# Regrouping the S5 tensor-engine work (lag kernels, octet outputs, output transposes) over the tiles of the PE array, with a matching row order for the GLU weights

A Trainium2 kernel in raw Bass, reviewed for correctness before it was run.

## The reference

~~~python
import math
import jax, jax.numpy as jnp
from jax import lax
import numpy as np
D_MODEL = 1024
BATCH = 1
SEQ = 512
DEPTH = 2
N_A_LAYERS = DEPTH // 2
N_B_LAYERS = DEPTH - N_A_LAYERS
S5_GROUP = 16
S5_GROUPS = D_MODEL // S5_GROUP
S5_STATE = 64
DT_MIN = 1e-3
DT_MAX = 1e-1
LAMBDA_RE_MAX = -1e-4
HEAD_DIM = 64
N_Q_HEADS = D_MODEL // HEAD_DIM
N_KV_HEADS = 4
Q_PER_KV = N_Q_HEADS // N_KV_HEADS
WINDOW = 128
BLOCK = 128
D_FF = 4 * D_MODEL
NORM_EPS = 1e-5
kernel_name = "yoco_s5_swa_sink_hybrid"
def rmsnorm(x, g):
    x32 = x.astype(jnp.float32)
    y = x32 * lax.rsqrt(jnp.mean(x32 * x32, axis=-1, keepdims=True) + NORM_EPS)
    return (y * g.astype(jnp.float32)).astype(x.dtype)
def s5_mixer(u, a_re, a_im, log_dt, b_re, b_im, c_re, c_im, d_skip, w_glu, b_glu):
    bsz, seq, _ = u.shape
    f32 = jnp.float32
    u32 = u.astype(f32)
    ug = u32.reshape(bsz, seq, S5_GROUPS, S5_GROUP)
    lam = lax.complex(jnp.minimum(a_re.astype(f32), LAMBDA_RE_MAX), a_im.astype(f32))
    dt = jnp.exp(log_dt.astype(f32))[:, None]
    lam_bar = jnp.exp(lam * dt)
    b_c = lax.complex(b_re.astype(f32), b_im.astype(f32))
    b_bar = ((lam_bar - 1.0) / lam)[:, :, None] * b_c
    bu = lax.complex(jnp.einsum('blgc,gpc->blgp', ug, jnp.real(b_bar)),
                     jnp.einsum('blgc,gpc->blgp', ug, jnp.imag(b_bar)))
    a = jnp.broadcast_to(lam_bar[None, None], (1, seq, S5_GROUPS, S5_STATE))
    def combine(left, right):
        a_l, b_l = left
        a_r, b_r = right
        return a_r * a_l, a_r * b_l + b_r
    _, states = lax.associative_scan(combine, (a, bu), axis=1)
    y = (jnp.einsum('blgp,gcp->blgc', jnp.real(states), c_re.astype(f32))
         - jnp.einsum('blgp,gcp->blgc', jnp.imag(states), c_im.astype(f32)))
    y = y.reshape(bsz, seq, D_MODEL) + d_skip.astype(f32) * u32
    y = jax.nn.gelu(y).astype(u.dtype)
    z = y @ w_glu + b_glu
    val, gate = jnp.split(z, 2, axis=-1)
    return val * jax.nn.sigmoid(gate)
def shared_kv(h, g_kv, w_kv, b_kv):
    bsz, seq, _ = h.shape
    kv = rmsnorm(h, g_kv) @ w_kv + b_kv
    k, v = jnp.split(kv, 2, axis=-1)
    return (k.reshape(bsz, seq, N_KV_HEADS, HEAD_DIM),
            v.reshape(bsz, seq, N_KV_HEADS, HEAD_DIM))
def window_blocks(t, nb):
    bsz = t.shape[0]
    tb = t.reshape(bsz, nb, BLOCK, N_KV_HEADS, HEAD_DIM)
    prev = jnp.concatenate([jnp.zeros_like(tb[:, :1]), tb[:, :-1]], axis=1)
    return jnp.moveaxis(jnp.concatenate([prev, tb], axis=2), 1, 0)
def swa_sink_attention(hn, k, v, w_q, b_q, sinks, w_o, b_o):
    bsz, seq, _ = hn.shape
    nb = seq // BLOCK
    f32 = jnp.float32
    scale = 1.0 / math.sqrt(HEAD_DIM)
    q = (hn @ w_q + b_q).reshape(bsz, nb, BLOCK, N_KV_HEADS, Q_PER_KV, HEAD_DIM)
    q = jnp.moveaxis(q, 1, 0)
    kw = window_blocks(k, nb)
    vw = window_blocks(v, nb)
    qi = jnp.arange(BLOCK)[:, None]
    kj = jnp.arange(2 * BLOCK)[None, :]
    diff = qi + BLOCK - kj
    band = (diff >= 0) & (diff < WINDOW)
    sink = sinks.astype(f32).reshape(N_KV_HEADS, Q_PER_KV)[None, :, :, None]
    def block_fn(args):
        n, qb, kb, vb = args
        s = jnp.einsum('bqkgd,bskd->bkgqs', qb.astype(f32), kb.astype(f32)) * scale
        valid = band & ((n - 1) * BLOCK + kj >= 0)
        s = jnp.where(valid, s, -jnp.inf)
        m = jnp.maximum(jnp.max(s, axis=-1), sink)
        p = jnp.exp(s - m[..., None])
        denom = jnp.sum(p, axis=-1) + jnp.exp(sink - m)
        o = jnp.einsum('bkgqs,bskd->bqkgd', p / denom[..., None], vb.astype(f32))
        return o.astype(hn.dtype)
    o = lax.map(block_fn, (jnp.arange(nb), q, kw, vw))
    o = jnp.moveaxis(o, 0, 1).reshape(bsz, seq, N_Q_HEADS * HEAD_DIM)
    return o @ w_o + b_o
def sq_relu_mlp(h, w_in, w_out):
    return jnp.square(jax.nn.relu(h @ w_in)) @ w_out
def setup_inputs(seed: int = 0) -> dict:
    key = jax.random.key(seed)
    ks = jax.random.split(key, 26)
    f32 = jnp.float32
    nrm = lambda k, shape, s: jax.random.normal(k, shape, f32) * s
    G, P, GC, D = S5_GROUPS, S5_STATE, S5_GROUP, D_MODEL
    HQ = N_Q_HEADS * HEAD_DIM
    HKV = N_KV_HEADS * HEAD_DIM
    x = jax.random.normal(ks[0], (BATCH, SEQ, D), f32)
    norm_mix = 1.0 + nrm(ks[1], (DEPTH, D), 0.02)
    norm_mlp = 1.0 + nrm(ks[2], (DEPTH, D), 0.02)
    norm_kv = 1.0 + nrm(ks[3], (D,), 0.02)
    norm_final = 1.0 + nrm(ks[4], (D,), 0.02)
    s5_a_re = -0.5 + nrm(ks[5], (N_A_LAYERS, G, P), 0.01)
    s5_a_im = (jnp.pi * jnp.arange(P, dtype=f32))[None, None, :] + nrm(ks[6], (N_A_LAYERS, G, P), 0.01)
    s5_log_dt = jax.random.uniform(ks[7], (N_A_LAYERS, G), f32, math.log(DT_MIN), math.log(DT_MAX))
    s5_b_re = nrm(ks[8], (N_A_LAYERS, G, P, GC), (2.0 * GC) ** -0.5)
    s5_b_im = nrm(ks[9], (N_A_LAYERS, G, P, GC), (2.0 * GC) ** -0.5)
    s5_c_re = nrm(ks[10], (N_A_LAYERS, G, GC, P), P ** -0.5)
    s5_c_im = nrm(ks[11], (N_A_LAYERS, G, GC, P), P ** -0.5)
    s5_d = nrm(ks[12], (N_A_LAYERS, D), 1.0)
    s5_w_glu = nrm(ks[13], (N_A_LAYERS, D, 2 * D), D ** -0.5)
    s5_b_glu = nrm(ks[14], (N_A_LAYERS, 2 * D), 0.01)
    w_kv = nrm(ks[15], (D, 2 * HKV), D ** -0.5)
    b_kv = nrm(ks[16], (2 * HKV,), 0.01)
    w_q = nrm(ks[17], (N_B_LAYERS, D, HQ), D ** -0.5)
    b_q = nrm(ks[18], (N_B_LAYERS, HQ), 0.01)
    sinks = nrm(ks[19], (N_B_LAYERS, N_Q_HEADS), 0.5)
    w_o = nrm(ks[20], (N_B_LAYERS, HQ, D), HQ ** -0.5)
    b_o = nrm(ks[21], (N_B_LAYERS, D), 0.01)
    w_mlp_in = nrm(ks[22], (DEPTH, D, D_FF), D ** -0.5)
    w_mlp_out = nrm(ks[23], (DEPTH, D_FF, D), D_FF ** -0.5)
    return {"x": x, "norm_mix": norm_mix, "norm_mlp": norm_mlp, "norm_kv": norm_kv,
            "norm_final": norm_final, "s5_a_re": s5_a_re, "s5_a_im": s5_a_im,
            "s5_log_dt": s5_log_dt, "s5_b_re": s5_b_re, "s5_b_im": s5_b_im,
            "s5_c_re": s5_c_re, "s5_c_im": s5_c_im, "s5_d": s5_d, "s5_w_glu": s5_w_glu,
            "s5_b_glu": s5_b_glu, "w_kv": w_kv, "b_kv": b_kv, "w_q": w_q, "b_q": b_q,
            "sinks": sinks, "w_o": w_o, "b_o": b_o, "w_mlp_in": w_mlp_in,
            "w_mlp_out": w_mlp_out}
def reference(x, norm_mix, norm_mlp, norm_kv, norm_final, s5_a_re, s5_a_im, s5_log_dt,
              s5_b_re, s5_b_im, s5_c_re, s5_c_im, s5_d, s5_w_glu, s5_b_glu, w_kv, b_kv,
              w_q, b_q, sinks, w_o, b_o, w_mlp_in, w_mlp_out):
    h = x
    k = v = None
    for layer in range(DEPTH):
        if layer < N_A_LAYERS:
            hn = rmsnorm(h, norm_mix[layer])
            h = h + s5_mixer(hn, s5_a_re[layer], s5_a_im[layer], s5_log_dt[layer],
                             s5_b_re[layer], s5_b_im[layer], s5_c_re[layer], s5_c_im[layer],
                             s5_d[layer], s5_w_glu[layer], s5_b_glu[layer])
        else:
            if layer == N_A_LAYERS:
                k, v = shared_kv(h, norm_kv, w_kv, b_kv)
            bi = layer - N_A_LAYERS
            hn = rmsnorm(h, norm_mix[layer])
            h = h + swa_sink_attention(hn, k, v, w_q[bi], b_q[bi], sinks[bi], w_o[bi], b_o[bi])
        h = h + sq_relu_mlp(rmsnorm(h, norm_mlp[layer]), w_mlp_in[layer], w_mlp_out[layer])
    return rmsnorm(h, norm_final)
_drawn_inputs = setup_inputs
def setup_inputs(seed=0):
    import zlib
    import numpy as np
    out = dict(_drawn_inputs(seed))
    spreads = {}
    factors = {'norm_mix': 6.371,
     'norm_kv': 8.0,
     'norm_final': 8.074,
     's5_a_re': 64.0,
     's5_b_glu': 8.0,
     'b_kv': 46.775,
     'b_q': 8.0,
     'sinks': 64.0,
     'b_o': 46.278}
    for name, (base, spread) in spreads.items():
        noise = np.random.default_rng([zlib.crc32(name.encode()), seed]).standard_normal(out[name].shape)
        drawn = base * np.exp(spread * noise) if base else spread * noise
        out[name] = __import__('jax').numpy.asarray(drawn.astype(out[name].dtype))
    for name, factor in factors.items():
        out[name] = (out[name] * factor).astype(out[name].dtype)
    return out
~~~

## The kernel before

This version passed the check below.

Parts that the change does not touch are left out, as marked.

~~~python
from contextlib import ExitStack
import numpy as np
import concourse.bass as bass
from concourse import mybir
F32 = mybir.dt.float32
F32R = mybir.dt.float32r
ALU = mybir.AluOpType
ACT = mybir.ActivationFunctionType
AX = mybir.AxisListType
P = 128
D = 1024
L = 512
KT = D // P
FF = 4 * D
NB_FF = FF // D
EPS = 1e-5
J = 8
NK = L // J
C = 16
G = D // C
S = 64
GP = G // 2
OCT = 8
NO = G // OCT
OGP = OCT // 2
HD = 64
NQ = 16
NKV = 4
BLK = 128
NBLK = L // BLK
QUADS = 4
LAM_MAX = -1e-4
U_GLU = 0
U_MLP = (U_GLU + 2 * KT, U_GLU + 2 * KT + 2 * NB_FF * KT + 4 + 2 * KT)
U_KV = U_MLP[0] + 2 * NB_FF * KT
U_Q = U_KV + 4
U_O = U_Q + KT
NU = U_MLP[1] + 2 * NB_FF * KT
assert U_O + KT == U_MLP[1] and U_GLU == 0
PRM = {}
_at = 0
# ... lines 42 to 44 left out
N_PRM = _at
NPOW = J + 1
CST = {}
_at = 0
for _name, _n in (("same_step", P), ("ident", P), ("ones", P)):
    CST[_name] = (_at, _at + _n)
    _at += _n
N_CST = _at
LAM = {}
_at = 0
for _name, _n in (("a_re", GP), ("a_im", GP), ("log_dt", GP), ("pow", NPOW), ("chunk", NK)):
    LAM[_name] = (_at, _at + _n)
    _at += _n
N_LAM = _at
COL = {}
# ... lines 60 to 64 left out
N_COL = _at
H_MLP = (KT, KT + NB_FF * KT + KT)
H_O = KT + NB_FF * KT
SETUP_EXP, SETUP_PH, SETUP_L, SETUP_X, SETUP_MS = 4, 10, 23, 43, 47
SETUP_R8, SETUP_RSTD = 6, 10
T_DMA = 16 * J
H_FIRST = KT - 3
STAT_A = (1, 3, 4, 5)
TWO_PI = 6.283185
PI_ = 3.1415925
ROUND = 1.5 * 2.0 ** 23
def build(nc, panels, xu_d, x_d, lam_d, prm_d, dd_d, cst_d, mask_d, col_d, out_d):
    ctx = ExitStack()
    with ctx:
        def sb(name, shape, dt=F32, where=ctx):
            return where.enter_context(nc.sbuf_tensor(name, shape, dt))
        def sem(name):
            return ctx.enter_context(nc.semaphore(name))
        ps = ctx.enter_context(nc.psum_tensor("ps", [P, 8, 512], F32))
# ... lines 84 to 96 left out
        k_both = sb("k_both", [P, OGP, J, C], where=early)
        rs = sb("rs", [P, 2, OGP, NK], where=early)
        early.close()
        w_hi = sb("w_hi", [P, 4, D], F32R)
# ... lines 101 to 112 left out
        stat = ps[:, 7, :]
        phases = t1.rearrange("p (g k) -> p g k", k=NK)
        ph_round = rstd.rearrange("p (g k) -> p g k", k=NK)
        setup = ExitStack()
        small = sb("small", [P, 16, GP], where=setup)
# ... lines 118 to 122 left out
        x_im = sb("x_im", [P, GP, J], where=setup)
        squares = sb("squares", [P, 2, OCT * NK], where=setup)
        setup.close()
        s5 = ExitStack()
# ... lines 127 to 130 left out
        lam = sb("lam", [P, N_LAM], where=s5)
        xy = sb("xy", [P, G, NK], where=s5)
        prm = sb("prm", [P, N_PRM], where=s5)
        c_sum = sb("c_sum", [P, GP * C], where=s5)
        cosk = sb("cosk", [P, GP, NK], where=s5)
        sink_ = sb("sink_", [P, GP, NK], where=s5)
        decay = sb("decay", [P, GP, NK], where=s5)
        l_re = sb("l_re", [P, GP, NPOW], where=s5)
        l_sum = sb("l_sum", [P, GP, NPOW], where=s5)
        l_dif = sb("l_dif", [P, GP, NPOW], where=s5)
        x_dif = sb("x_dif", [P, GP, J], where=s5)
        rstd_u = sb("rstd_u", [P, 2, NK], where=s5)
        r8 = sb("r8", [P, GP], where=s5)
        turn8 = sb("turn8", [P, GP], where=s5)
# ... lines 145 to 150 left out
        toep = sb("toep", [P, 2, 4, 2, P], where=s5)
        st = sb("st", [P, 2, 2, OGP, NK + 1], where=s5)
        y_k = sb("y_k", [P, J, OGP * C], where=s5)
        dd = sb("dd", [P, 2, NO, 2, C], where=s5)
        s5.close()
        w_ri, k_out = (w_0, w_1, w_2), (k_even, k_odd)
        b_sum = prm[:, PRM["g"][0]:PRM["g"][1]]
        hid = sb("hid", [P, 2, 2, KT, L], F32R)
# ... lines 159 to 205 left out
        def wait(eng, s, value):
            if not (isinstance(value, int) and value <= 0):
                eng.wait_ge(s, value)
        def C_(name):
            a, b = CST[name]
            return cst[:, a:b]
        def LM(name):
            a, b = LAM[name]
            return lam[:, a:b]
        def COLS(name):
            a, b = COL[name]
            return col[:, a:b]
        def PR(name):
            a, b = PRM[name]
            return prm[:, a:b]
        def octet(t, o):
            return t[:, o * OGP * C:(o + 1) * OGP * C].rearrange("p (g c) -> p g c", c=C)
        def pairs_of(o):
            return slice(o * OGP, (o + 1) * OGP)
        t_ps = ps[:, 1, :].rearrange("p (n g) -> p n g", g=GP)
        ph_ps, mag_ps, lim_ps, sq_ps = (ps[:, b, 0:GP * NPOW].rearrange("p (g n) -> p g n", n=NPOW) for b in (0, 5, 7, 2))
        xa_ps = ps[:, 2, 0:GP * J].rearrange("p (g n) -> p g n", n=J)
        tanh_ps = ps[:, 4, 288:352].rearrange("p (n g) -> p n g", g=GP)
        xsum_ps, xre_ps = (ps[:, 5, a:a + GP * J].rearrange("p (g n) -> p g n", n=J) for a in (0, 256))
        ident, ones = C_("ident"), C_("ones")
        def window(n):
            return slice(BLK if n == 0 else 0, 2 * BLK)
        def halves_of(n):
            return (1,) if n == 0 else (0, 1)
        block = ctx.enter_context(nc.Block())
        @block.sync
        def _(sp):
            sp.dma_start(lam[:], lam_d).then_inc(s_lam, 16)
            sp.dma_start(prm[:], prm_d).then_inc(s_prm, 16)
            sp.dma_start(cst[:], cst_d).then_inc(s_cst, 16)
            sp.dma_start(dd[:], dd_d).then_inc(s_dd, 16)
            for c in range(4):
                part = slice(2 * c * OCT, (2 * c + 2) * OCT)
                sp.dma_start(xy[:, part, :], xu_d[:, part, :]).then_inc(s_xu[c], 16)
            sp.dma_start(col[:], col_d).then_inc(s_col, 16)
            for s in range(2):
# ... lines 247 to 274 left out
            for c in range(2):
                cols = slice(c * L // 2, (c + 1) * L // 2)
                for m in range(0, KT, 2):
                    wait(sp, out_t, KT * c + m + 2)
# ... lines 279 to 281 left out
        def _(pool):
# ... lines 283 to 292 left out
            def weights_sum(o):
                pool.wait_ge(w_part, 3 * o + 3)
                wait(pool, y_mm, o - 2)
                tt(w_ri[o % 3][:, 0], w_mul[:, 0], w_mul[:, 2], sub).then_inc(w_done, 1)
                tt(w_ri[o % 3][:, 1], w_mul[:, 1], w_mul[:, 0], sub).then_inc(w_done, 1)
            def project_im(o):
                wait(pool, p_done, 2 * o - 2)
                tt(k_im[:, o % 2], octet(PR("b_re"), o).unsqueeze(2).to_broadcast([P, OGP, J, C]),
                   x_dif[:, pairs_of(o), :].unsqueeze(3).to_broadcast([P, OGP, J, C]), mul).then_inc(k_part, 1)
            def inputs(o):
                part = xy[:, o * OCT:(o + 1) * OCT, :]
                tt(part, part, rstd_u[:, 0].unsqueeze(1).to_broadcast([P, OCT, NK]), mul).then_inc(u_done, 1)
            nc.gpsimd.memset(p_0[:], 0.0).then_inc(zeroed, 1)
            nc.gpsimd.memset(st[:], 0.0).then_inc(zeroed, 1)
            nc.gpsimd.memset(toep[:], 0.0).then_inc(zeroed, 1)
            nc.gpsimd.memset(decay[:, :, 0:1], 0.0).then_inc(zeroed, 1)
# ... lines 309 to 314 left out
            wait(pool, s_dd, 16)
            tt(dd[:, 0], dd[:, 0], dd[:, 1], mul).then_inc(setup_p, 1)
            wait(pool, setup_v, SETUP_L)
            weights_mul(0)
# ... lines 319 to 323 left out
            wait(pool, s_cst, 16)
            nc.gpsimd.tensor_scalar(minus[:], ident, -1.0, 0.0, mul, add).then_inc(negated, 1)
            project_im(1)
            weights_mul(1)
# ... lines 328 to 358 left out
        def _(a):
# ... lines 360 to 374 left out
            a.wait_ge(setup_a, SETUP_R8)
            act_fn(decay[:, :, 1:], r8[:].unsqueeze(2).to_broadcast([P, GP, NK - 1]), ACT.Copy).then_inc(decayed, 1)
            for o in range(NO):
                wait(a, s_xu[o // 2], 16)
                wait(a, sq_used, o - 1)
                act_fn(squares[:, o % 2, :], xy[:, o * OCT:(o + 1) * OCT, :].rearrange("p g k -> p (g k)"),
                       ACT.Square).then_inc(sq_ready, 1)
            wait(a, setup_v, SETUP_MS)
            act_fn(rstd_u[:, 0], rstd_u[:, 1], ACT.Sqrt).then_inc(setup_a, 1)
            def frame(c):
                wait(a, frame_v, 3 * c + 3)
                pairs = slice(8 * c, 8 * c + 8)
                act_fn(sink_[:, pairs], phases, ACT.Sin, scale=TWO_PI).then_inc(frame_a, 1)
                act_fn(cosk[:, pairs], phases, ACT.Sin, scale=PI_).then_inc(frame_a, 1)
# ... lines 389 to 392 left out
            def copy_p(o):
# ... lines 394 to 396 left out
                for e in range(2):
                    r = slice(64 * e, 64 * e + 64)
                    act_fn(p_0[r, :, :, e, 0:C], p_ri[r, o % 2, :, :, 0, :], ACT.Copy).then_inc(p_copied, 1)
            def evacuate_v(o):
# ... lines 401 to 409 left out
            def gelu(o):
                wait(a, y_mm, o + 1)
                wait(a, y_turned, o)
                act_fn(y_k.rearrange("p j (g c) -> p g j c", c=C), ps[:, 3, :].rearrange("p (g j c) -> p g j c", j=J, c=C),
                       ACT.Gelu_apprx_tanh).then_inc(gelu_done, 1)
            def y_to_hi(o):
# ... lines 416 to 465 left out
            def mlp(layer):
# ... lines 467 to 479 left out
                if layer:
                    for c in range(2):
                        for m in range(KT // 2, KT):
                            half_square(U0, c, m)
                            if c == 1 and m == KT // 2:
                                deviation(0)
                    deviation(1)
            def half_square(U0, c, m):
                cols = slice(c * L // 2, (c + 1) * L // 2)
                a.wait_ge(bank_free, 4 + U0 + KT // 2 * c + m + 1)
                a.wait_ge(sq_acc, 3 * (KT - 1) + (3 * c if m > KT // 2 + 1 else 0) + m - 2)
                act_fn(t2[:, m % 2, cols], h[:, m, cols], ACT.Square).then_inc(sq_tmp, 1)
            def deviation(c):
                cols = slice(c * L // 2, (c + 1) * L // 2)
                a.wait_ge(stat_mm, 4 + c)
                act_fn(rstd[:, cols], ps[:, 7, cols], ACT.Sqrt, scale=1.0 / D, bias=eps[:, 0:1]).then_inc(stat_a, 1)
# ... lines 496 to 499 left out
            def exps(Q):
                u, n, q = Q // NBLK, Q % NBLK, Q % 2
                a.wait_ge(m_step, 3 * Q + 3)
                at = slice(window(n).start, 2 * BLK + 1)
                for j in range(4):
                    act_fn(s_sb[:, q, j, at], s_sb[:, q, j, at], ACT.Exp, bias=negm[:, q, j:j + 1],
# ... lines 506 to 529 left out
        def _(v):
# ... lines 531 to 537 left out
            def in_sb(i):
                return small[:, i]
            def in_ps(i):
                return t_ps[:, i]
            def over_pow(t):
                return t.unsqueeze(2).to_broadcast([P, GP, NPOW])
            def over_j(t):
                return t.unsqueeze(2).to_broadcast([P, GP, J])
            nc.vector.memset(eps[:], EPS).then_inc(bank_free, 4)
            wait(v, s_lam, 16)
# ... lines 548 to 554 left out
            assert count[0] == SETUP_EXP
            link(ts(in_ps(2), in_ps(2), 1.0 / (2.0 * np.pi), None, mul))
            link(ts(in_sb(5), in_ps(2), ROUND, ROUND, add, sub))
            link(tt(in_ps(2), in_ps(2), in_sb(5), sub))
# ... lines 559 to 603 left out
            def products(o):
                return ps[:, 4 + 2 * (o % 2), :]
            def project_mul(o):
                wait(v, p_done, 2 * o)
# ... lines 608 to 614 left out
            def project_sum(o):
# ... lines 616 to 620 left out
                def row(t):
                    return t.rearrange("p g j c -> p (g j c)")
                tt(row(p_ri[:, q, 0]), products(o), row(k_both[:]), sub).then_inc(p_done, 1)
                tt(row(p_ri[:, q, 1]), products(o), row(k_im[:, q]), add).then_inc(p_done, 1)
            def mean_square():
                wait(v, sq_used, NO)
                link(nc.vector.tensor_reduce(rstd_u[:, 0], ps[:, 6, :].rearrange("p (g k) -> p k g", k=NK), AX.X, add))
                link(ts(rstd_u[:, 0], rstd_u[:, 0], 1.0 / D, EPS, mul, add))
                link(nc.vector.reciprocal(rstd_u[:, 1], rstd_u[:, 0]))
                assert count[0] == SETUP_MS
            def frame(c):
                pairs = slice(8 * c, 8 * c + 8)
                turned = products(c - 1).rearrange("p (g k) -> p g k", k=NK)
                wait(v, st_done, 2 * c)
                tt(turned, turn8[:, pairs].unsqueeze(2).to_broadcast([P, 8, NK]),
                   LM("chunk").unsqueeze(1).to_broadcast([P, 8, NK]), mul).then_inc(frame_v, 1)
                v.wait_ge(frame_v, 3 * c + 1)
                ts(ph_round, turned, ROUND, ROUND, add, sub).then_inc(frame_v, 1)
# ... lines 639 to 641 left out
            def run_states(o):
                q = o % 2
                cos = cosk[:, pairs_of(o), :].rearrange("p g k -> p (g k)").unsqueeze(1).to_broadcast([P, 2, OGP * NK])
                sin = sink_[:, pairs_of(o), :].rearrange("p g k -> p (g k)").unsqueeze(1).to_broadcast([P, 2, OGP * NK])
                r8_k = decay[:, pairs_of(o), :].rearrange("p g k -> p (g k)")
                b = ps[:, 4 + 2 * q, :].rearrange("p (r n) -> p r n", r=2)
# ... lines 648 to 668 left out
                def pairs(t):
                    return t.rearrange("p (g k) -> p g k", k=NK)
                tt(st[:, q, 0, :, 1:], pairs(b[:, 0]), rs[:, 1], sub).then_inc(st_done, 1)
                tt(st[:, q, 1, :, 1:], pairs(b[:, 1]), rs[:, 0], add).then_inc(st_done, 1)
            wait(v, setup_p, 4)
            project_mul(0)
# ... lines 675 to 688 left out
            def tile(t, m):
                return t[:, bass.ds(m, 1), :].rearrange("p a n -> p (a n)")
            def normed(norm, n_base, m, outs):
                for i, (g, dst) in enumerate(outs):
# ... lines 693 to 695 left out
                if m > 0:
                    v.wait_ge(sq_tmp, norm * KT + m + 1)
                    wait(v, sq_acc, norm * (KT - 1) + m - 1)
                    tt(acc[:] if m == KT - 1 else sq_sum, sq_sum, t2[:, m % 2, :], ALU.add).then_inc(sq_acc, 1)
            def inverse(n, cols=False):
                wait(v, stat_mm, n + 1)
                if cols:
# ... lines 703 to 723 left out
            def mlp(layer):
# ... lines 725 to 727 left out
                def hidden(b, par):
                    for m in range(KT):
                        U = base + m + (0 if isinstance(b, int) and b == 0 else 2 * KT * b - KT)
# ... lines 731 to 768 left out
                def half_output(c, m):
                    U0 = base + (2 * NB_FF - 1) * KT
                    cols = slice(c * L // 2, (c + 1) * L // 2)
                    v.wait_ge(unit_done, U0 + KT // 2 * c + m + 1)
                    tt(h[:, m, cols], ps[:, (m + shift) % 4, cols], h[:, m, cols], ALU.add).then_inc(bank_free, 1)
# ... lines 774 to 779 left out
                def scaled(c, tiles):
                    cols = slice(c * L // 2, (c + 1) * L // 2)
                    if tiles[0] == 0:
                        wait(v, stat_a, STAT_A[3] + c)
# ... lines 784 to 801 left out
            mlp(0)
            inverse(1, cols=True)
            wait(v, stat_a, STAT_A[1])
            for t in range(2):
# ... lines 806 to 856 left out
            def next_queries(Q):
                if Q % 2 == 0 and 2 + Q // 2 < KT:
                    queries(2 + Q // 2)
            skewed([(turned, 2), (denominators, 1), (maxima, 0), (o_low, 3), (next_queries, 0)])
            for m in range(KT):
                v.wait_ge(unit_done, U_O + 1 + m)
                stt(h[:, m, :], ps[:, (m + 2) % 4, :], COLS("b_o")[:, m:m + 1], h[:, m, :],
                    ALU.add, ALU.add).then_inc(bank_free, 1)
                v.wait_ge(bank_free, 4 + U_O + 1 + m)
                normed(2, 3 * KT + m, m, [("g_mlp1", act)])
                v.sem_inc(h_added, 1)
            mlp(1)
        @block.tensor
        def _(pe):
            mm, turn = nc.tensor.matmul, nc.tensor.transpose
            wait(pe, s_cst, 16)
            for o in range(NO):
                wait(pe, sq_ready, o + 1)
                mm(ps[:, 6, :], C_("same_step"), squares[:, o % 2, :], start=(o == 0), stop=(o == NO - 1)
                   ).then_inc(sq_used, 1)
            def fold(o):
                wait(pe, p_done, 2 * o + 2)
                wait(pe, v_evac, o)
                for ri in range(2):
                    for g in range(OGP):
                        last = turn(ps[:, ri, g * P:(g + 1) * P], p_ri[:, o % 2, ri, g].rearrange("p j c -> p (j c)"),
                                    ident)
                last.then_inc(t_mm, 1)
            def sums(o):
                q = o % 2
                wait(pe, v_evac, o + 1)
                wait(pe, u_done, o + 1)
                wait(pe, st_done, 2 * o - 2)
                for g in range(OGP):
                    for ri in range(2):
                        for e in range(2):
                            last = mm(ps[64 * e:64 * e + 64, 4 + 2 * q, (ri * OGP + g) * NK:(ri * OGP + g + 1) * NK],
                                      v_ri[:, q, ri, g, 64 * e:64 * e + 64], xy[:, o * OCT + 2 * g + e, :],
                                      start=True, stop=True)
                last.then_inc(b_mm, 1)
            def lags(o):
                wait(pe, w_done, 2 * o + 2)
                wait(pe, p_copied, 2 * o + 2)
                wait(pe, k_evac, 4 * o)
                if o == 0:
                    wait(pe, setup_p, 5)
                halves = (slice(0, 64), slice(64, P))
                for g2 in range(2):
                    for ri in range(2):
                        for half, r in enumerate(halves):
                            mm(ps[r, 2, g2 * P:(g2 + 1) * P], p_0[:, ri, 2 * half + g2].rearrange("p e c -> p (e c)"),
                               w_ri[o % 3][:, ri, 2 * half + g2, 0:J, :].rearrange("p j c -> p (j c)"),
                               start=(ri == 0), stop=False, skip_group_check=True)
                    for r in halves:
                        last = mm(ps[r, 2, g2 * P:g2 * P + C], ident[r, r], dd[r, 0, o, g2, :], start=False, stop=True,
                                  skip_group_check=True)
                last.then_inc(k_mm, 1)
            def outputs(o):
                q = o % 2
                wait(pe, gelu_done, o)
                wait(pe, t_in[q], T_DMA * (o // 2 + 1))
                for g in range(OGP):
                    for e in range(2):
                        mm(ps[64 * e:64 * e + 64, 3, g * P:(g + 1) * P], xy[:, o * OCT + 2 * g + e, :],
                           toep[:, q, 2 * (g // 2) + e, g % 2, :], start=(g == 0), stop=False, skip_group_check=True)
                wait(pe, st_done, 2 * o + 2)
                for g in range(OGP):
                    for ri in range(2):
                        for e in range(2):
                            r = slice(64 * e, 64 * e + 64)
                            last = mm(ps[r, 3, g * P:(g + 1) * P], st[r, q, ri, g, 0:NK],
                                      w_ri[o % 3][r, ri, g, 1:J + 1, :].rearrange("p j c -> p (j c)"), start=False,
                                      stop=(g == OGP - 1 and ri == 1), skip_group_check=True)
                last.then_inc(y_mm, 1)
            def turn_y(o):
                wait(pe, gelu_done, o + 1)
                wait(pe, y_lo, o)
                for j in range(J):
                    for e in range(2):
                        r = slice(64 * e, 64 * e + 64)
                        last = mm(ps[r, 7, j * NK:(j + 1) * NK], y_k[r, j, :], ident[r, r], start=(j == 0), stop=False,
                                  skip_group_check=True)
                last.then_inc(y_turned, 1)
            def rest_y(o):
                wait(pe, negated, 1)
                wait(pe, y_hi, o + 1)
                mm(ps[:, 7, :], minus[:], hid[:, 0, 0, o, :], start=False, stop=True,
                   skip_group_check=True).then_inc(y_rest, 1)
            def paired(U, s, x, ready, tiles=range(KT), shift=0):
                if tiles[0] == 0:
                    pe.wait_ge(w_split, U + 2)
                    pe.wait_ge(bank_free, U + 2)
                for k in tiles:
                    wait(pe, ready[0], ready[1] + k)
                    w = slice(k * P, (k + 1) * P)
                    for b in (s, s + 1):
                        to = ps[:, (b + shift) % 4, :]
                        mm(to, w_hi[:, b, w], x[:, 0, k, :], start=(k == 0), stop=False)
                        mm(to, w_hi[:, b, w], x[:, 1, k, :], start=False, stop=False)
                        last = mm(to, w_lo[:, b, w], x[:, 0, k, :], start=False, stop=(k == KT - 1))
                        if k == KT - 1:
                            last.then_inc(unit_done, 1)
            fold(0)
            sums(0)
            lags(0)
            for o in range(NO):
                if o > 1:
                    rest_y(o - 2)
                if o + 1 < NO:
                    fold(o + 1)
                    lags(o + 1)
                    sums(o + 1)
                    if o > 0:
                        turn_y(o - 1)
                else:
                    wait(pe, v_evac, NO)
                    paired(U_GLU, 0, hid[:, 0], (y_lo, 1), range(2))
                    turn_y(o - 1)
                    paired(U_GLU, 0, hid[:, 0], (y_lo, 1), range(2, 4))
                outputs(o)
            rest_y(NO - 2)
            paired(U_GLU, 0, hid[:, 0], (y_lo, 1), range(4, 6))
            turn_y(NO - 1)
            def unit(U, s, x, ready=None, tiles=range(KT), bank=None, free=None):
                bank = s if bank is None else bank
                if tiles[0] == 0:
                    pe.wait_ge(w_split, U + 1)
                    pe.wait_ge(*(free or (bank_free, U + 1)))
                for k in tiles:
                    if ready is not None:
                        wait(pe, ready[0], ready[1] + ready[2] * k)
                    w = slice(k * P, (k + 1) * P)
                    mm(ps[:, bank, :], w_hi[:, s, w], x[:, 0, k, :], start=(k == 0), stop=False)
                    mm(ps[:, bank, :], w_hi[:, s, w], x[:, 1, k, :], start=False, stop=False)
                    last = mm(ps[:, bank, :], w_lo[:, s, w], x[:, 0, k, :], start=False, stop=(k == KT - 1))
                if tiles[-1] == KT - 1:
                    last.then_inc(unit_done, 1)
            def units(n, U0, x, shift=0):
                with pe.Fori(0, n // 4) as i:
                    for s in range(4):
                        unit(U0 + 4 * i + s, s, x, bank=(s + shift) % 4)
            def stats(norm):
                wait(pe, sq_acc, (norm + 1) * (KT - 1))
                mm(ps[:, 7, :], ones, acc[:], start=True, stop=True).then_inc(stat_mm, 1)
            def column_stats():
                for n in range(NBLK):
                    last = mm(ps[:, 6, n:n + 1], acc[:, n * P:(n + 1) * P], ones[:, 0:1], start=True, stop=True)
                last.then_inc(stat_col_mm, 1)
            def mlp(layer):
                base = U_MLP[layer]
# ... lines 1007 to 1026 left out
            def final(U0, x, shift):
                pe.wait_ge(hid_lo, 2 * NB_FF * KT)
                units(KT // 2, U0, x, shift)
                for c in range(2):
                    cols = slice(c * L // 2, (c + 1) * L // 2)
                    for s in range(4):
                        U = U0 + 4 + s
# ... lines 1034 to 1036 left out
                        for k in range(KT):
                            w = slice(k * P, (k + 1) * P)
                            mm(to, w_hi[:, s, w], x[:, 0, k, cols], start=(k == 0), stop=False)
                            mm(to, w_hi[:, s, w], x[:, 1, k, cols], start=False, stop=False)
                            last = mm(to, w_lo[:, s, w], x[:, 0, k, cols], start=False, stop=(k == KT - 1))
                        last.then_inc(unit_done, 1)
                        if c == 1 and s == 0:
                            half_stats(0)
                half_stats(1)
            def half_stats(c):
                cols = slice(c * L // 2, (c + 1) * L // 2)
                wait(pe, sq_acc, 3 * (KT - 1) + 3 * c + KT - 2)
                wait(pe, stat_a, STAT_A[3] - 1 + c)
                mm(ps[:, 7, cols], ones, acc[:, cols], start=True, stop=False)
                wait(pe, sq_tmp, 4 * KT + KT // 2 * c)
                mm(ps[:, 7, cols], ones, t2[:, (KT - 1) % 2, cols], start=False, stop=True).then_inc(stat_mm, 1)
            paired(U_GLU, 0, hid[:, 0], (y_lo, 1), range(6, KT - 1))
            rest_y(NO - 1)
# ... lines 1055 to 1065 left out
            for n in range(NBLK):
                tok = slice(n * P, (n + 1) * P)
                out = ps[:, 2 + n // 2, (n % 2) * 2 * P:(n % 2 + 1) * 2 * P].rearrange("p (a m) -> p a m", a=2)
                for k in range(KT):
                    w = slice(k * P, (k + 1) * P)
                    mm(out, act[:, 0, k, tok], w_hi[:, 2:4, w], start=(k == 0), stop=False)
                    mm(out, act[:, 0, k, tok], w_lo[:, 2:4, w], start=False, stop=False)
                    last = mm(out, act[:, 1, k, tok], w_hi[:, 2:4, w], start=False, stop=(k == KT - 1))
            last.then_inc(unit_done, 2)
            def query_unit(m, tiles):
                free = 4 + U_KV + m + 1 if m < 2 else 4 + U_KV + 4 if m < 4 else 4 + U_Q + m - 1
# ... lines 1077 to 1086 left out
            def scores(Q):
# ... lines 1088 to 1092 left out
                for t in range(2):
                    for e in range(2):
                        r = slice(64 * e, 64 * e + 64)
                        last = mm(ps[:, e, t * 2 * BLK + at.start:(t + 1) * 2 * BLK], qT[r, 2 * u + t, n * BLK:(n + 1) * BLK],
                                  kT[r, u // 2, (n - 1) * BLK + at.start:(n + 1) * BLK], start=True, stop=True)
                last.then_inc(s_mm, 1)
            def turn_p(Q):
                u, n, q = Q // NBLK, Q % NBLK, Q % 2
# ... lines 1101 to 1103 left out
                for j in range(4):
                    for b in halves_of(n):
                        at = (j % 2) * 2 * BLK + b * BLK
                        last = turn(ps[:, 4 + j // 2, at:at + BLK], s_sb[:, q, j, b * BLK:(b + 1) * BLK], ident)
                last.then_inc(pt_mm, 1)
            def mix(Q):
                u, n, q = Q // NBLK, Q % NBLK, Q % 2
                pe.wait_ge(pt_a, Q + 1)
                pe.wait_ge(pt_v, Q + 1)
                wait(pe, ot_lo, Q - 1)
                halves = halves_of(n)
                for t in range(2):
                    for b in halves:
                        for e in range(2):
                            kvh = 2 * (u // 2) + e
                            last = mm(ps[64 * e:64 * e + 64, 6 + q, t * BLK:(t + 1) * BLK],
                                      v_sb[:, n - 1 + b, kvh * HD:(kvh + 1) * HD], pT[:, q, 2 * e + t, b, :],
                                      start=(b == halves[0]), stop=(b == 1))
                last.then_inc(o_mm, 1)
            early, middle = range(0, 4), range(4, 6)
            beside = {Q: [(query_unit, 2 + (Q + 1) // 2, first_half if Q % 2 else second_half)]
                      for Q in range(2 * (KT - 2) - 1)}
            last_quad = QUADS * NBLK - 1
            beside[last_quad - 4] = [(out_unit, 0, early)]
            beside[last_quad - 3] = [(out_unit, 1, early)]
            beside[last_quad + 1] = [(out_unit, 2, early), (out_unit, 0, middle)]
            beside[last_quad + 2] = [(out_unit, 3, early), (out_unit, 1, middle)]
            def dense(Q):
                for work, m, tiles in beside.get(Q, []):
                    work(m, tiles)
            skewed([(scores, 0), (dense, None), (mix, 2), (turn_p, 1)])
            out_unit(2, middle)
            out_unit(3, middle)
            for m in range(4):
                out_unit(m, range(6, KT))
            for m in range(4, KT):
                unit(U_O + m, m % 4, hid[:, 1], bank=(m + 2) % 4)
            mlp(1)
def query_bank(m):
    return m if m < 2 else 2 + m % 2
def skewed(stages):
    last = QUADS * NBLK
    longest = max(lag for _, lag in stages if lag is not None)
    for Q in range(last + longest):
        for stage, lag in stages:
            if lag is None:
                stage(Q)
            elif 0 <= Q - lag < last:
                stage(Q - lag)
def _feature_rows(a):
    return a.T.reshape(KT, P, L).transpose(1, 0, 2)
def _panels(w):
    n = w.shape[1] // P
    return w.reshape(KT, P, n, P).transpose(2, 1, 0, 3).reshape(n, P, KT * P)
def kernel(**inputs):
    from concourse import bacc
    from concourse.bass_utils import run_bass_kernel_spmd
    f = {k: np.asarray(v) for k, v in inputs.items()}
    x = f["x"][0]
    def states(a):
        a = a.reshape((GP, 2, S) + a.shape[2:])
        return np.moveaxis(a, 0, 2).reshape((P, GP) + a.shape[3:])
    def cols(a):
        return a.reshape(-1, P).T
    def rows(a):
        return np.broadcast_to(a, (P, a.size))
    group = NQ // NKV
    by_row_half = [(2 * (u // 2) + e) * group + (2 * u + t) % group for u in range(QUADS) for e in range(2) for t in range(2)]
    heads = [(2 * (t // group) + e) * group + t % group for t in range(NQ // 2) for e in range(2)]
    panels = []
    octets = f["s5_w_glu"][0].reshape(NO, OGP, 2, C, 2 * D)
    glu = _panels(octets.transpose(0, 2, 1, 3, 4).reshape(D, 2 * D))
    for m in range(KT):
        panels += [glu[m], glu[KT + m]]
    def mlp(layer):
        w_in = _panels(f["w_mlp_in"][layer])
        w_out = [_panels(f["w_mlp_out"][layer][b * D:(b + 1) * D]) for b in range(NB_FF)]
        order = [w_in[0:KT]]
        for b in range(1, NB_FF):
            order += [w_in[b * KT:(b + 1) * KT], w_out[b - 1]]
        order.append(w_out[NB_FF - 1])
        return [p for block in order for p in block]
    panels += mlp(0)
    panels += list(_panels(f["w_kv"]))
    panels += list(_panels(f["w_q"][0].reshape(D, NQ, HD)[:, heads].reshape(D, D)))
    panels += list(_panels(f["w_o"][0].reshape(NQ, HD, D)[heads].reshape(D, D)))
    panels += mlp(1)
    def pair_rows(a):
        return np.broadcast_to(a.reshape(GP, 2, 1, C), (GP, 2, S, C)).transpose(1, 2, 0, 3).reshape(P, -1)
    lam = np.concatenate([
        states(f["s5_a_re"][0]), states(f["s5_a_im"][0]), states(np.broadcast_to(f["s5_log_dt"][0][:, None], (G, S))),
        rows(np.arange(NPOW)), rows(np.arange(NK))], axis=1).astype(np.float32)
    prm = np.concatenate([
        states(f["s5_c_re"][0].transpose(0, 2, 1)).reshape(P, -1),
        states(f["s5_c_im"][0].transpose(0, 2, 1)).reshape(P, -1),
        states(f["s5_b_re"][0]).reshape(P, -1), states(f["s5_b_im"][0]).reshape(P, -1),
        pair_rows(f["norm_mix"][0])], axis=1)
    def diagonals(a):
        d = np.zeros((2, 2, 32, NO, 2, C), np.float32)
        a = a.reshape(NO, 2, 2, 2, C)
        for c in range(C):
            d[:, :, c, :, :, c] = a[..., c].transpose(1, 3, 0, 2)
        return d.reshape(P, NO, 2, C)
    dd = np.stack([diagonals(f["s5_d"][0]), diagonals(f["norm_mix"][0])], axis=1)
    b_kv, b_glu = f["b_kv"], f["s5_b_glu"][0]
    col = np.concatenate([
        cols(b_glu[:D]), cols(b_glu[D:]), cols(f["norm_mlp"][0]), cols(f["norm_kv"]), cols(f["norm_mix"][1]),
        cols(f["norm_mlp"][1]), cols(f["norm_final"]), cols(b_kv[:NKV * HD]),
        cols(f["b_q"][0].reshape(NQ, HD)[heads].reshape(-1)), cols(f["b_o"][0]), rows(b_kv[NKV * HD:]),
        rows(f["sinks"][0][by_row_half])], axis=1)
    step = np.arange(P) // C
    cst = np.concatenate([
        step[:, None] == step[None, :], np.eye(P), np.ones((P, P))], axis=1).astype(np.float32)
    back = np.arange(BLK)[:, None] + BLK - np.arange(2 * BLK)[None, :]
    inside = (back >= 0) & (back < BLK)
    mask = np.where(inside, 0.0, -1e30).astype(np.float32)
    arrays = {
        "panels": np.stack(panels),
        "xu": x.reshape(NK, J, G, C)[:, ::-1].transpose(1, 3, 2, 0).reshape(P, G, NK),
        "x_rows": _feature_rows(x), "lam": lam, "prm": prm, "dd": dd, "cst": cst, "mask": mask, "col": col,
    }
    arrays = {k + "_in": np.ascontiguousarray(v) for k, v in arrays.items()}
    nc = bacc.Bacc("TRN2", target_bir_lowering=False, num_devices=1)
    aps = [nc.dram_tensor(k, v.shape, F32, kind="ExternalInput").ap() for k, v in arrays.items()]
    out = nc.dram_tensor("out", (KT, P, L), F32, kind="ExternalOutput").ap()
    build(nc, *aps, out)
    r = run_bass_kernel_spmd(nc, [arrays], core_ids=[0])
    return r.results[0]["out"].transpose(2, 0, 1).reshape(1, L, D)
~~~

## The change

The state matmuls of an octet used only two of the four 64×64 tiles of the PE array, always the diagonal ones. Odd pairs now send their output to the opposite partition half, and the loop visits four different tiles in a row, so that they can run at once. The skip-term diagonals and the transposes of `y_k` become full-row matmuls against column slices of the identity, which needs fewer instructions for the diagonals and fewer changes of tile shape. The host permutes the rows of `w_glu` to match the new feature order.

~~~diff
--- before.py
+++ after.py
@@ -905,37 +905,39 @@
                     for ri in range(2):
                         for half, r in enumerate(halves):
                             mm(ps[r, 2, g2 * P:(g2 + 1) * P], p_0[:, ri, 2 * half + g2].rearrange("p e c -> p (e c)"),
                                w_ri[o % 3][:, ri, 2 * half + g2, 0:J, :].rearrange("p j c -> p (j c)"),
-                               start=(ri == 0), stop=False, skip_group_check=True)
-                    for r in halves:
-                        last = mm(ps[r, 2, g2 * P:g2 * P + C], ident[r, r], dd[r, 0, o, g2, :], start=False, stop=True,
-                                  skip_group_check=True)
+                               start=(g2 == 0 and ri == 0), stop=False, skip_group_check=True)
+                for r in halves:
+                    last = mm(ps[r, 2, 0:2 * P].rearrange("p (g n) -> p g n", g=2)[:, :, 0:C], ident[:, r], dd[:, 0, o],
+                              start=False, stop=True, skip_group_check=True)
                 last.then_inc(k_mm, 1)
+            def out_half(g, e):
+                return slice(64 * (e ^ g % 2), 64 * (e ^ g % 2) + 64)
             def outputs(o):
                 q = o % 2
                 wait(pe, gelu_done, o)
                 wait(pe, t_in[q], T_DMA * (o // 2 + 1))
                 for g in range(OGP):
                     for e in range(2):
-                        mm(ps[64 * e:64 * e + 64, 3, g * P:(g + 1) * P], xy[:, o * OCT + 2 * g + e, :],
+                        mm(ps[out_half(g, e), 3, g * P:(g + 1) * P], xy[:, o * OCT + 2 * g + e, :],
                            toep[:, q, 2 * (g // 2) + e, g % 2, :], start=(g == 0), stop=False, skip_group_check=True)
                 wait(pe, st_done, 2 * o + 2)
-                for g in range(OGP):
+                for g2 in range(0, OGP, 2):
                     for ri in range(2):
-                        for e in range(2):
-                            r = slice(64 * e, 64 * e + 64)
-                            last = mm(ps[r, 3, g * P:(g + 1) * P], st[r, q, ri, g, 0:NK],
-                                      w_ri[o % 3][r, ri, g, 1:J + 1, :].rearrange("p j c -> p (j c)"), start=False,
-                                      stop=(g == OGP - 1 and ri == 1), skip_group_check=True)
+                        for g in (g2, g2 + 1):
+                            for e in range(2):
+                                r = slice(64 * e, 64 * e + 64)
+                                last = mm(ps[out_half(g, e), 3, g * P:(g + 1) * P], st[r, q, ri, g, 0:NK],
+                                          w_ri[o % 3][r, ri, g, 1:J + 1, :].rearrange("p j c -> p (j c)"), start=False,
+                                          stop=(g == OGP - 1 and ri == 1), skip_group_check=True)
                 last.then_inc(y_mm, 1)
             def turn_y(o):
                 wait(pe, gelu_done, o + 1)
                 wait(pe, y_lo, o)
                 for j in range(J):
-                    for e in range(2):
-                        r = slice(64 * e, 64 * e + 64)
-                        last = mm(ps[r, 7, j * NK:(j + 1) * NK], y_k[r, j, :], ident[r, r], start=(j == 0), stop=False,
+                    for r in (slice(0, 64), slice(64, P)):
+                        last = mm(ps[r, 7, j * NK:(j + 1) * NK], y_k[:, j, :], ident[:, r], start=(j == 0), stop=False,
                                   skip_group_check=True)
                 last.then_inc(y_turned, 1)
             def rest_y(o):
                 wait(pe, negated, 1)
@@ -1171,9 +1173,9 @@
     by_row_half = [(2 * (u // 2) + e) * group + (2 * u + t) % group for u in range(QUADS) for e in range(2) for t in range(2)]
     heads = [(2 * (t // group) + e) * group + t % group for t in range(NQ // 2) for e in range(2)]
     panels = []
     octets = f["s5_w_glu"][0].reshape(NO, OGP, 2, C, 2 * D)
-    glu = _panels(octets.transpose(0, 2, 1, 3, 4).reshape(D, 2 * D))
+    glu = _panels(np.stack([octets[:, g, [g % 2, 1 - g % 2]] for g in range(OGP)], axis=2).reshape(D, 2 * D))
     for m in range(KT):
         panels += [glu[m], glu[KT + m]]
     def mlp(layer):
         w_in = _panels(f["w_mlp_in"][layer])
~~~

## The check

The check is the build for the chip, then a run in the instruction-level simulator with its race detector on. The run must end, and the outputs must be finite and agree with the reference within bounds. The ways it can end:

A. it passes
B. a data race: two accesses to the same memory (SBUF, PSUM or DRAM) that nothing orders, a PSUM bank conflict among them
C. a semaphore race: a wait that different increments can meet, or an increment or clear that is not ordered with a wait and can change what the wait sees
D. deadlock or hang: instructions wait on each other for ever, whether the build finds the cycle, the simulator stops, or the run times out
E. NaN or inf turns up in an output or on the way
F. wrong values: finite, but they differ from the reference by more than the check allows
G. a read of memory that was never written or still holds another tile's data, or an access out of bounds
H. the build refuses the kernel: no space, an operand or instruction that the hardware rules do not allow, or a check of the builder such as low-precision accumulation
I. the chip stops the program with an error

## The review, before the run

**State matmuls in `outputs`, bank 3 (highest risk).** Each contracts 64 rows `r = 64*e..` and writes `ps[out_half(g, e), 3, ...]`. The issue order for `g2 = 0`, `ri = 0` is:
- g=0, e=0: rows 0-63 to partitions 0-63.
- g=0, e=1: rows 64-127 to partitions 64-127.
- g=1, e=0: rows 0-63 to partitions 64-127.
- g=1, e=1: rows 64-127 to partitions 0-63.

Before the change, row half e only ever wrote partition half e. Now the first and fourth matmuls come from different row tiles of one tiling mode and write the same bank and the same two quadrants, 128 fp32 columns each. So do the second and third.

No semaphore stands between them, and the loop order exists to let them overlap. The Trainium skill's "PSUM — Partial Sum Buffer" page says that different row tiles must not access one bank at once, that software must order them, and that it measured a collision error for this case per bank × quadrant. Disjoint columns do not help, because the hazard is the bank and not the address.

Elsewhere the kernel keeps to this rule. `scores` gives each row half its own bank with `ps[:, e, ...]`. The toeplitz matmuls, `sums` and `mix` contract all 128 rows. Whether the race detector models row tiles inside one engine is not visible. If it treats PE writes as plainly in order, nothing else here fails.

**Written bits in `outputs`.** The g=0 toeplitz matmuls carry `start` for both halves and clear all of bank 3. Later g find their bits clear and overwrite. Each (half, column block) is named by exactly one (g, e), so the state matmuls add onto the right block. All 128×512 elements are written before gelu. Safe.

**`lags`, bank 2.** `start=(g2 == 0 and ri == 0)` fires once per half and clears that half's two quadrants over the whole bank. The g2=1, ri=0 matmul then overwrites columns 128-255, and ri=1 adds. The diagonal output is [64, 2, 16] and `dd[:, 0, o]` is [128, 2, 16]. `ident[:, r]` selects rows r, so the sum equals the old one. `dd` is fully loaded, so zero times it is finite. `k_mm` still rises once per octet on the final matmul, and `k_evac` 4*o still guards reuse. Safe.

**`turn_y`, bank 7.** `y_k[:, j, :]` against `ident[:, r]` gives `y_k[r.start+n, j, m]`, as before. Gelu writes all 128 partitions, and `gelu_done` o+1 covers the wider read. The two column tiles write different quadrants and use all rows. `start` at j=0 clears each half. `y_turned` still gets one increment per octet. Safe.

**Semaphores.** `y_mm`, `k_mm` and `y_turned` each keep one increment per octet, on the last matmul issued. Waits on `st_done`, `t_in`, `gelu_done` and `y_lo` are unchanged. No new cycle or shared count appears.

**Host layout.** Output half h of pair g now holds group e = h ^ (g % 2). `octets[:, g, [g % 2, 1 - g % 2]]` has shape [8, 2, 16, 2048]. Stacking on axis 2 gives [8, 2, 4, 16, 2048], which is the (half, g, c) order that `turn_y` produces. The visible consumers of y are the hi/lo split and the GLU contraction, so the permutation cancels. Values agree.

**Shapes and tile positions.** The off-diagonal 64×64 positions (0,64) and (64,0) start on legal multiples of 32. Three-dimensional output and moving patterns already appear in the KV matmuls. A refused build is unlikely.

**Numerics.** Each element of `lags`, `outputs` and `turn_y` keeps its order of accumulation, plus exact zero terms from the wider contractions. No added NaN source was found.

Least trust: the state-matmul loop in `outputs`, where both row halves meet in each quadrant of bank 3 with nothing ordering them.

Chances: A 42%, B 46%, C 1%, D 1%, E 1%, F 3%, G 1%, H 3%, I 2%.

Forecast: B

## The result

The version failed with a data race.

~~~text
PsumBankConflict: PSUM bank conflict (core 0): PE WRITE(ps) and the earlier PE WRITE(ps) both use PSUM bank 3, partitions 64-95, and nothing orders them: the earlier instruction is PE instruction #86 and engine PE is only synchronized with PE instructions through #50. PSUM collision: two Tensor Engine matmuls from different row tiles (stationary operands at SBUF partitions 64 and 0, tiling mode 64x64) write the same PSUM bank quadrant (partitions 64-127 and 64-127) without ordering. The PE array runs different row tiles of one tiling mode concurrently; on trn2 this is NRT error 1004 (PSUM_COLLISION) at 4 or more fp32 columns per matmul and silently wrong sums at 1-2 columns. Order the two with a semaphore wait, or put them on different banks. (neuron-cc's scheduler fences such pairs, in a pass concourse does not run; Tile serializes the accesses to each PSUM bank.)
Prior Instruction I-3182 :  PE Matmult out=[dt.float32@ps_set+263680:[[4096, 64], [1, 128]]] in=[dt.float32@w_0_set+73744:[[1152, 64], [1, 128]], dt.float32@st_set+66560:[[1040, 64], [1, 64]]] start_tensor_calc=False stop_tensor_calc=False tile_size=(64, 64) tile_position=(64, 64) 
Current Instruction I-3183 :  PE Matmult out=[dt.float32@ps_set+263808:[[4096, 64], [1, 128]]] in=[dt.float32@w_0_set+160:[[1152, 64], [1, 128]], dt.float32@st_set+65:[[1040, 64], [1, 64]]] start_tensor_calc=False stop_tensor_calc=False tile_size=(64, 64) tile_position=(0, 64) 
~~~

## The repair

A later version passed the same check. Against the failing version:

~~~diff
--- before.py
+++ after.py
@@ -103,18 +103,19 @@
         acc = sb("acc", [P, L])
         rstd = sb("rstd", [P, L])
         rcol = sb("rcol", [P, NBLK])
         scol = sb("scol", [P, NBLK])
         t1 = sb("t1", [P, L])
         t2 = sb("t2", [P, 2, L])
         gate_sb = sb("gate_sb", [P, 2])
         eps = sb("eps", [P, 1])
         minus = sb("minus", [P, P], F32R)
+        y_ps = ps.rearrange("p b n -> p (b n)")[:, 2 * L + 2 * P:3 * L + 2 * P]
         sq_sum = ps[:, 4, :]
         stat = ps[:, 7, :]
         phases = t1.rearrange("p (g k) -> p g k", k=NK)
         ph_round = rstd.rearrange("p (g k) -> p g k", k=NK)
         setup = ExitStack()
         small = sb("small", [P, 16, GP], where=setup)
         mag_arg = sb("mag_arg", [P, GP, NPOW], where=setup)
         ph_turn = sb("ph_turn", [P, GP, NPOW], where=setup)
         sin_l = sb("sin_l", [P, GP, NPOW], where=setup)
@@ -404,19 +405,19 @@
             def evacuate_k(o):
                 wait(a, k_mm, o + 1)
                 wait(a, t_in[o % 2], T_DMA * (o // 2))
                 for x in range(4):
                     act_fn(k_out[o % 2][:, x].rearrange("c g n -> c (g n)"), ps[32 * x:32 * x + C, 2, 0:2 * P],
                            ACT.Copy).then_inc(k_evac, 1)
             def gelu(o):
                 wait(a, y_mm, o + 1)
                 wait(a, y_turned, o)
-                act_fn(y_k.rearrange("p j (g c) -> p g j c", c=C), ps[:, 3, :].rearrange("p (g j c) -> p g j c", j=J, c=C),
+                act_fn(y_k.rearrange("p j (g c) -> p g j c", c=C), y_ps.rearrange("p (g j c) -> p g j c", j=J, c=C),
                        ACT.Gelu_apprx_tanh).then_inc(gelu_done, 1)
             def y_to_hi(o):
                 wait(a, y_turned, o + 1)
                 act_fn(hid[:, 0, 0, o, :], ps[:, 7, :], ACT.Copy).then_inc(y_hi, 1)
             def y_to_lo(o):
                 wait(a, y_rest, o + 1)
                 if o == NO - 2:
                     wait(a, t_in[1], T_DMA * NO // 2)
                 act_fn(hid[:, 0, 1, o, :], ps[:, 7, :], ACT.Copy).then_inc(y_lo, 1)
@@ -892,50 +893,54 @@
                         for e in range(2):
                             last = mm(ps[64 * e:64 * e + 64, 4 + 2 * q, (ri * OGP + g) * NK:(ri * OGP + g + 1) * NK],
                                       v_ri[:, q, ri, g, 64 * e:64 * e + 64], xy[:, o * OCT + 2 * g + e, :],
                                       start=True, stop=True)
                 last.then_inc(b_mm, 1)
             def lags(o):
                 wait(pe, w_done, 2 * o + 2)
                 wait(pe, p_copied, 2 * o + 2)
                 wait(pe, k_evac, 4 * o)
+                wait(pe, gelu_done, o - 1)
                 if o == 0:
                     wait(pe, setup_p, 5)
                 halves = (slice(0, 64), slice(64, P))
                 for g2 in range(2):
                     for ri in range(2):
                         for half, r in enumerate(halves):
                             mm(ps[r, 2, g2 * P:(g2 + 1) * P], p_0[:, ri, 2 * half + g2].rearrange("p e c -> p (e c)"),
                                w_ri[o % 3][:, ri, 2 * half + g2, 0:J, :].rearrange("p j c -> p (j c)"),
                                start=(g2 == 0 and ri == 0), stop=False, skip_group_check=True)
                 for r in halves:
                     last = mm(ps[r, 2, 0:2 * P].rearrange("p (g n) -> p g n", g=2)[:, :, 0:C], ident[:, r], dd[:, 0, o],
                               start=False, stop=True, skip_group_check=True)
                 last.then_inc(k_mm, 1)
-            def out_half(g, e):
-                return slice(64 * (e ^ g % 2), 64 * (e ^ g % 2) + 64)
+            def out_of(g, e):
+                half, at = 64 * (e ^ g % 2), (2 * e + g // 2) * P
+                return y_ps[half:half + 64, at:at + P]
             def outputs(o):
                 q = o % 2
                 wait(pe, gelu_done, o)
                 wait(pe, t_in[q], T_DMA * (o // 2 + 1))
-                for g in range(OGP):
-                    for e in range(2):
-                        mm(ps[out_half(g, e), 3, g * P:(g + 1) * P], xy[:, o * OCT + 2 * g + e, :],
-                           toep[:, q, 2 * (g // 2) + e, g % 2, :], start=(g == 0), stop=False, skip_group_check=True)
+                for e in (1, 0):
+                    if e == 0 and o + 1 < NO:
+                        wait(pe, k_evac, 4 * o + 8)
+                    for g in range(OGP):
+                        mm(out_of(g, e), xy[:, o * OCT + 2 * g + e, :],
+                           toep[:, q, 2 * (g // 2) + e, g % 2, :], start=(g < 2), stop=False, skip_group_check=True)
                 wait(pe, st_done, 2 * o + 2)
                 for g2 in range(0, OGP, 2):
                     for ri in range(2):
                         for g in (g2, g2 + 1):
                             for e in range(2):
                                 r = slice(64 * e, 64 * e + 64)
-                                last = mm(ps[out_half(g, e), 3, g * P:(g + 1) * P], st[r, q, ri, g, 0:NK],
+                                last = mm(out_of(g, e), st[r, q, ri, g, 0:NK],
                                           w_ri[o % 3][r, ri, g, 1:J + 1, :].rearrange("p j c -> p (j c)"), start=False,
-                                          stop=(g == OGP - 1 and ri == 1), skip_group_check=True)
+                                          stop=(ri == 1 and g2 == 2), skip_group_check=True)
                 last.then_inc(y_mm, 1)
             def turn_y(o):
                 wait(pe, gelu_done, o + 1)
                 wait(pe, y_lo, o)
                 for j in range(J):
                     for r in (slice(0, 64), slice(64, P)):
                         last = mm(ps[r, 7, j * NK:(j + 1) * NK], y_k[:, j, :], ident[:, r], start=(j == 0), stop=False,
                                   skip_group_check=True)
                 last.then_inc(y_turned, 1)
@@ -1168,19 +1173,20 @@
     def cols(a):
         return a.reshape(-1, P).T
     def rows(a):
         return np.broadcast_to(a, (P, a.size))
     group = NQ // NKV
     by_row_half = [(2 * (u // 2) + e) * group + (2 * u + t) % group for u in range(QUADS) for e in range(2) for t in range(2)]
     heads = [(2 * (t // group) + e) * group + t % group for t in range(NQ // 2) for e in range(2)]
     panels = []
     octets = f["s5_w_glu"][0].reshape(NO, OGP, 2, C, 2 * D)
-    glu = _panels(np.stack([octets[:, g, [g % 2, 1 - g % 2]] for g in range(OGP)], axis=2).reshape(D, 2 * D))
+    glu = np.stack([octets[:, (i ^ e)::2, e] for i in range(2) for e in range(2)], axis=1)
+    glu = _panels(glu.reshape(D, 2 * D))
     for m in range(KT):
         panels += [glu[m], glu[KT + m]]
     def mlp(layer):
         w_in = _panels(f["w_mlp_in"][layer])
         w_out = [_panels(f["w_mlp_out"][layer][b * D:(b + 1) * D]) for b in range(NB_FF)]
         order = [w_in[0:KT]]
         for b in range(1, NB_FF):
             order += [w_in[b * KT:(b + 1) * KT], w_out[b - 1]]
         order.append(w_out[NB_FF - 1])
~~~

## Which parts matter

Each of these was run through the same check:

- only the part of the repair at lines 112 to 112 (from `sq_sum = ps[:, 4, :]`) of the failing version: failed with a data race, as before
- only the part of the repair at lines 901 to 901 (from `if o == 0:`) of the failing version: failed with a data race, as before
- the repair without its part at lines 413 to 413 (from `act_fn(y_k.rearrange("p j (g c) -> p g j c", c=C), ps[:, 3, :].rearran`) of the failing version: read memory that it had not written, or went out of bounds ("RuntimeError: Attempt to read data for psum tensor ps (id: 1) accessed memory that's partially uninitialized")
- the repair without its part at lines 901 to 901 (from `if o == 0:`) of the failing version: failed with a data race ("PsumBankConflict: PSUM bank conflict (core 0): PE WRITE(ps) and the earlier Activation READ(ps) both use PSUM bank 2, partitions 0-31, and nothing orders them: the earlier instruction is Activation instruction #44 and engine PE is only synchronized with Activation instructions through #43. Two engines may not access one 2048-byte PSUM bank within the same 32-partition quadrant at the same time, reads included and whether or not their bytes overlap (here partitions 0-127 on Activation and 0-63 on PE): the bank is one single-ported RAM per partition and th")

## Why

**The fault.** It lies in the state-matmul loop of `outputs`. The line `mm(ps[out_half(g, e), 3, g * P:(g + 1) * P], st[r, q, ri, g, 0:NK],` lets both 64-row halves of the PE array write the same partitions of bank 3 with no wait between them. Before the change, row half e wrote only partition half e, so each quadrant of bank 3 had one row tile. `out_half` crosses the halves for odd g; to judge by the code, the old loop order would have left crossed matmuls unordered as well.

**The pair in the message.** It can be read off the operands.
- The prior matmul writes `ps_set+263680`. Subtracting 64 × 4096 leaves 1536, which is bank 3, column 0. Its `st_set+66560` is 64 × 1040, so it is row 64 with q = 0, ri = 0, g = 0. This is g=0, e=1, at `tile_position=(64, 64)`.
- The current matmul writes `ps_set+263808`, which leaves 1664: bank 3, column 128. Its `st_set+65` is row 0 with g = 1, since one slot is NK+1 = 65 wide. This is g=1, e=0, at `tile_position=(0, 64)`.

They are the second and third matmuls of the `g2 = 0`, `ri = 0` step, issued back to back. `w_0` and q = 0 allow o = 0 or o = 6. All octets run the same loop. Different columns do not separate the two, because the conflict is per bank and quadrant.

**What removes it.** `out_of` replaces `out_half`, with `at = (2 * e + g // 2) * P` into `y_ps`. That view covers flat columns 1280 to 1791, which are columns 256-511 of bank 2 and columns 0-255 of bank 3. For e = 0, `at` is 0 or 128, in bank 2. For e = 1 it is 256 or 384, in bank 3. Each row tile now owns a bank, while all four array tiles can still run together. This is a cure: the message itself names different banks as a remedy, and no ordering is hidden from the detector.

**What follows from the move.**
- `start=(g < 2)` clears both halves of each bank once.
- The gelu must read `y_ps`. Without that line the run fails on partly uninitialized PSUM, since half of the octet's output is no longer in bank 3.
- Bank 2 also holds the `lags` result, so `wait(pe, gelu_done, o - 1)` makes `lags(o)` wait until gelu has read octet o-2 out. Without it, a PE write on partitions 0-63 meets an Activation read on partitions 0-127 in bank 2. Of the two Activation reads of bank 2 shown for the octets, gelu's covers all 128 partitions, while each read of `evacuate_k` covers 16.
- `wait(pe, k_evac, 4 * o + 8)` guards the other direction. `lags(o + 1)` is issued before `outputs(o)`, and its four evacuations bring the count to 4(o+1)+4. The repair without this wait was not run.
- The host `glu` permutation changes because each half now orders its groups by (e, g // 2). Without it the features would be mismatched; not run.

**What the part runs decide.** The `y_ps` definition alone and the `gelu_done` wait alone leave the original race. So the wait is not the cure; by the code it answers the new bank sharing. In both runs that omit one part, the failure involves gelu's read of PSUM, to judge by the code. Gelu waits on `y_mm`, so a whole pass of `outputs` had gone by without the original complaint.

**What has nothing to do with it.** The single `start` and the three-dimensional diagonal matmul in `lags`, and the full-row `turn_y`, stay as they were in the passing version.

**Not settled.** `out_of` was not run by itself. Whether a semaphore wait between the crossing matmuls in bank 3 would also pass was not run.

## On a chip

Yes, it would do harm. The tool message and the Trainium skill's "PSUM — Partial Sum Buffer" page both say that two TensorE writes from different row tiles of one tiling mode into one bank and quadrant raise error 1004 at four or more fp32 columns, and these matmuls write 128 columns each. No chip run of this kernel is shown.

## The review in hindsight

The forecast was right, and so was the place. The deciding step was to list the four matmuls of one step with their row half and partition half, and then to note that crossed pairs share a bank and two quadrants: "So do the second and third." That is exactly the pair the tool reported. The comparison with `scores`, which gives each row half its own bank, supported it.

The weak point is the weight given to the result: A at 42% against B at 46%. The doubt was not about the kernel but about the checker: "Whether the race detector models row tiles inside one engine is not visible." Nothing in the code could settle that. Of the areas that were declared safe, the matmuls of `lags` and all of `turn_y` were kept unchanged in the version that passed; `lags` gained one wait, for the new bank sharing. The host permutation was judged consistent; it was replaced in the repair, and no run shown tested its values.

## What to carry to other kernels

When a change spreads matmuls over more tiles of the PE array, list for each one its stationary start partition, its output partitions and its PSUM bank. Two different row tiles of one tiling mode must not meet in one bank and quadrant without a wait or an explicit drain, even in different columns and on one engine. Giving each row tile its own bank keeps the overlap. If that bank has another user, check that every reader and writer of it in the same quadrants is ordered against the new reads and writes: dropping one such wait here brought a fresh bank conflict.
